# A change to a kernel

A Trainium2 kernel in Tile. Each change is traced through the code before it is run; then its result is given, and at the end why.

## The inputs

From the reference program:

~~~python
D_MODEL = 1024
BATCH = 1
SEQ = 1024
DEPTH = 1
DEC_BATCH = 1
DEC_SEQ = 32
PAST_LEN = 512
CHUNK = 64
CONV_W = 4
D_LRU = D_MODEL
LRU_HEADS = 8
LRU_BLOCK = D_LRU // LRU_HEADS
LRU_C = 8.0
D_SSD = D_MODEL
SSD_HEADS = 16
SSD_HEAD_DIM = D_SSD // SSD_HEADS
SSD_GROUPS = 2
SSD_HPG = SSD_HEADS // SSD_GROUPS
SSD_STATE = 128
D_XBC = D_SSD + 2 * SSD_GROUPS * SSD_STATE
D_MIX = D_LRU + D_SSD
IN_COLS = 2 * D_LRU + D_XBC + D_SSD + SSD_HEADS
EPS = 1e-6
kernel_name = "hawk_ssd_parallel_streaming_encoder_step"
_drawn_inputs = setup_inputs
def setup_inputs(seed: int = 0) -> dict:
    key = jax.random.key(seed)
    ks = jax.random.split(key, 32)
    nrm = lambda k, s, sc: jax.random.normal(k, s, jnp.float32) * sc
    a0 = jax.random.uniform(ks[20], (DEPTH, D_LRU), jnp.float32, 0.9, 0.999)
    dt0 = jnp.exp(jax.random.uniform(ks[21], (DEPTH, SSD_HEADS), jnp.float32,
                                     np.log(1e-3), np.log(1e-1)))
    return {
        'x_prompt': nrm(ks[0], (BATCH, SEQ, D_MODEL), 1.0),
        'x_sample': nrm(ks[1], (DEC_BATCH, DEC_SEQ, D_MODEL), 1.0),
        'c_prompt': nrm(ks[2], (BATCH, D_MODEL), 1.0),
        'c_sample': nrm(ks[3], (DEC_BATCH, D_MODEL), 1.0),
        'state_lru_conv': nrm(ks[4], (DEPTH, DEC_BATCH, CONV_W - 1, D_LRU), 1.0),
        'state_lru_h': nrm(ks[5], (DEPTH, DEC_BATCH, D_LRU), 1.0),
        'state_ssd_conv': nrm(ks[6], (DEPTH, DEC_BATCH, CONV_W - 1, D_XBC), 1.0),
        'state_ssd': nrm(ks[7], (DEPTH, DEC_BATCH, SSD_GROUPS, SSD_HPG, SSD_HEAD_DIM, SSD_STATE), 0.1),
        'norm_g': 1.0 + nrm(ks[8], (DEPTH, D_MODEL), 0.02),
        'w_ada': nrm(ks[9], (DEPTH, D_MODEL, 3 * D_MODEL), 0.5 * D_MODEL ** -0.5),
        'b_ada': nrm(ks[10], (DEPTH, 3 * D_MODEL), 0.01),
        'w_in': nrm(ks[11], (DEPTH, D_MODEL, IN_COLS), D_MODEL ** -0.5),
        'lru_conv_w': nrm(ks[12], (DEPTH, CONV_W, D_LRU), CONV_W ** -0.5),
        'lru_conv_b': nrm(ks[13], (DEPTH, D_LRU), 0.01),
        'lru_w_a': nrm(ks[14], (DEPTH, LRU_HEADS, LRU_BLOCK, LRU_BLOCK), LRU_BLOCK ** -0.5),
        'lru_b_a': nrm(ks[15], (DEPTH, D_LRU), 0.01),
        'lru_w_x': nrm(ks[16], (DEPTH, LRU_HEADS, LRU_BLOCK, LRU_BLOCK), LRU_BLOCK ** -0.5),
        'lru_b_x': nrm(ks[17], (DEPTH, D_LRU), 0.01),
        'lru_lambda': jnp.log(a0) - jnp.log1p(-a0),
        'ssd_conv_w': nrm(ks[18], (DEPTH, CONV_W, D_XBC), CONV_W ** -0.5),
        'ssd_conv_b': nrm(ks[19], (DEPTH, D_XBC), 0.01),
        'ssd_dt_bias': dt0 + jnp.log(-jnp.expm1(-dt0)),
        'ssd_a_log': jnp.log(jax.random.uniform(ks[22], (DEPTH, SSD_HEADS), jnp.float32, 1.0, 16.0)),
        'ssd_d': 1.0 + nrm(ks[23], (DEPTH, SSD_HEADS), 0.1),
        'ssd_norm_g': 1.0 + nrm(ks[24], (DEPTH, D_SSD), 0.02),
        'w_out': nrm(ks[25], (DEPTH, D_MIX, D_MODEL), D_MIX ** -0.5),
        'final_norm_g': 1.0 + nrm(ks[26], (D_MODEL,), 0.02),
    }
def setup_inputs(seed=0):
    import zlib
    import numpy as np
    out = dict(_drawn_inputs(seed))
    spreads = {}
    factors = {'lru_b_a': 26.518,
     'lru_b_x': 8.0,
     'ssd_conv_b': 3.297,
     'ssd_d': 8.0,
     'ssd_norm_g': 27.243,
     'final_norm_g': 7.664}
    for name, (base, spread) in spreads.items():
        noise = np.random.default_rng([zlib.crc32(name.encode()), seed]).standard_normal(out[name].shape)
        drawn = base * np.exp(spread * noise) if base else spread * noise
        out[name] = __import__('jax').numpy.asarray(drawn.astype(out[name].dtype))
    for name, factor in factors.items():
        out[name] = (out[name] * factor).astype(out[name].dtype)
    return out
~~~

## The kernel

This version passes the check below. Parts that the changes do not touch are left out, as marked.

~~~python
from contextlib import ExitStack
import concourse.bass as bass
import concourse.tile as tile
from concourse import mybir
from concourse._compat import with_exitstack
from concourse.masks import make_identity
F32 = mybir.dt.float32
F32R = mybir.dt.float32r
AF = mybir.ActivationFunctionType
OP = mybir.AluOpType
D = 1024
T = 1024
TS = 32
KT = 8
Q = 128
NCH = 8
TW = 1060
S0 = 1028
HW = 1058
RAW = TW + 3
EPS = 1e-6
BLK = ((0, 384), (384, 384), (768, 290))
OBLK = ((0, 384), (384, 384), (768, 292))
OW = 384
P_NG, P_BADA, P_LCW, P_LCB = 0, 8, 32, 64
P_BA, P_BX, P_LAM = 72, 80, 88
P_SCW, P_SCB, P_SD, P_SNG, P_FG = 96, 144, 156, 164, 172
P_LH, P_LCS, P_SCS = 180, 188, 212
P_DTB, P_ALOG = 248, 264
NPAR = 280
WARM = 8
@with_exitstack
def encoder_step(ctx: ExitStack, tc: tile.TileContext, a, o):
    nc = tc.nc
    PS = bass.MemoryType.PSUM
    left = tc.using_default_side("left")
    ctx.enter_context(left)
    const = ctx.enter_context(tc.tile_pool(name="const", bufs=1))
    wpool = ctx.enter_context(tc.tile_pool(name="wpool", bufs=2))
    psum = ctx.enter_context(tc.tile_pool(name="psum", bufs=4, space=PS))
    dram = ctx.enter_context(tc.tile_pool(name="dram", bufs=1, space=bass.MemoryType.DRAM))
    dma = nc.sync.dma_start
    def pbank(shape, name, tag="g"):
        return psum.tile(shape, F32, name=name, tag=tag)
    cT = const.tile([128, KT, 2], F32, name="cT")
    par = const.tile([128, NPAR], F32, name="par")
    def pc(base, i=0, n=1):
        return par[:, base + i:base + i + n]
    ident = const.tile([128, 128], F32, name="ident")
    ones = const.tile([128, 160], F32, name="ones")
    eps = const.tile([128, 1], F32, name="eps")
    ge = const.tile([128, 128], F32, name="ge")
    sel = const.tile([4, 2], F32, name="sel")
    def fetch_unit(src):
        raw = wpool.tile([128, KT, 128], F32, name="wraw", tag="wraw", bufs=3)
        dma(raw, src)
        return raw
    def split_unit(raw, pool=None, tag="", eng=nc.vector):
        hi = (pool or wpool).tile([128, KT, 128], F32R, name="whi", tag="whi" + tag, bufs=1 if pool else 3)
        nc.scalar.copy(hi, raw)
        lo = (pool or wpool).tile([128, KT, 128], F32R, name="wlo", tag="wlo" + tag, bufs=1 if pool else 3)
        eng.tensor_sub(lo, raw, hi.bitcast(F32))
        return hi, lo
    def load_unit(src):
        return split_unit(fetch_unit(src))
    sc = const.tile([128, KT, 2], F32, name="sc")
    cst = const.tile([128, KT, 4], F32R, name="cst")
    Acol = const.tile([128, KT, 2], F32, name="Acol")
    gate = const.tile([128, KT, 2], F32, name="gate")
    b1 = const.tile([128, KT], F32, name="b1")
    def ada_split(ps, w):
        for kk in range(KT):
            nc.tensor.matmul(ps, lhsT=cst[:, kk, :], rhs=w[0][:, kk, :], start=(kk == 0), stop=False)
            nc.tensor.matmul(ps, lhsT=cst[:, kk, :], rhs=w[1][:, kk, :], start=False, stop=(kk == KT - 1))
    def ada_columns(row, r, k0, n):
        pcol = pbank([128, n, 2], "ada_c")
        for i in range(n):
            nc.tensor.matmul(pcol[:, i, :], lhsT=row[0:r, (k0 + i) * 128:(k0 + i + 1) * 128], rhs=sel[0:r],
                             start=True, stop=True)
        return pcol
    with tc.using_default_side("right"):
        rpool = ctx.enter_context(tc.tile_pool(name="rpool", bufs=1))
    hpool_cm = tc.tile_pool(name="hpool", bufs=1)
    hpool = hpool_cm.__enter__()
    hhi = hpool.tile([128, KT, HW], F32R, name="hhi")
    hlo = hpool.tile([128, KT, HW], F32R, name="hlo")
    cpool_cm = tc.tile_pool(name="cpool", bufs=1)
    cpool = cpool_cm.__enter__()
    st_cm = tc.tile_pool(name="startup", bufs=1)
# ... lines 90 to 92 left out
    xrs = st.tile([128, 9], F32, name="xrs")
    def load_x(i):
        if i < 7:
            xtok[i] = st.tile([128, D], F32, name=f"xtok{i}")
        else:
            xtok[i] = cpool.tile([128, D], F32, name=f"xtok{i}", tag="u", bufs=2)
        dma(xtok[i][0:xtiles[i][1]], xtiles[i][0])
    def stat_x(i):
        r = xtiles[i][1]
        rs = xrs[0:r, i:i + 1]
        junk = cpool.tile([128, D], F32, name="junk", tag="zs", bufs=1)
        nc.scalar.activation(junk[0:r], xtok[i][0:r], AF.Square, accum_out=rs)
        nc.scalar.activation(rs, rs, AF.Sqrt, scale=1.0 / D, bias=eps[0:r])
    def norm_x(i):
        r = xtiles[i][1]
        rs = xrs[0:r, i:i + 1]
        nc.vector.reciprocal(rs, rs)
        nc.vector.tensor_scalar(xtok[i][0:r], xtok[i][0:r], rs, None, op0=OP.mult)
    def h_tile(g, k):
        c0 = BLK[g][0]
# ... lines 113 to 118 left out
        parts = [(0, off, 0)] if g < 2 else [(0, 256, 0), (256, 288, 1)]
        for (s, e, w) in parts:
            sl = slice(c0 + s, c0 + e)
            nc.scalar.activation(hhi[:, k, sl], ps[:, s:e], AF.Copy, scale=Acol[:, k, w:w + 1])
            nc.vector.scalar_tensor_tensor(hlo[:, k, sl], ps[:, s:e], Acol[:, k, w:w + 1],
                                           hhi[:, k, sl].bitcast(F32), op0=OP.mult, op1=OP.subtract)
    def mm_part(out, w, b, kk):
        hi, lo = w
        c0, n = BLK[b]
        hh = hhi[:, kk, c0:c0 + n]
        hl = hlo[:, kk, c0:c0 + n]
        nc.tensor.matmul(out, lhsT=hi[:, kk, :], rhs=hh, start=(kk == 0), stop=False)
        nc.tensor.matmul(out, lhsT=hi[:, kk, :], rhs=hl, start=False, stop=False)
        nc.tensor.matmul(out, lhsT=lo[:, kk, :], rhs=hh, start=False, stop=(kk == KT - 1))
    def mm_block(out, w, b):
        for kk in range(KT):
            mm_part(out, w, b, kk)
    EV = {0: ((0, 384, 0, 0),), 1: ((0, 384, 384, 0),), 2: ((0, 256, 768, 0), (256, 288, S0, 1))}
    def evacuate(dst, off, func, banks, P, order):
        sb = wpool.tile([128, 2], F32, name="sb", tag="sb", bufs=3)
        nc.vector.tensor_copy(sb[0:P], banks[2][0:P, 288:290])
        for b in order:
            for (s, e, d, w) in EV[b]:
                nc.scalar.activation(dst[0:P, off + d:off + d + e - s], banks[b][0:P, s:e], func,
                                     bias=sb[0:P, w:w + 1])
    def project(w, order=(2, 0, 1), banks=None):
        banks = dict(banks or {})
        for b in order:
            if b not in banks:
                banks[b] = pbank([128, BLK[b][1]], f"pj{b}", tag="main")
                mm_block(banks[b], w, b)
        return banks
    wdt = st.tile([128, KT, 16], F32, name="wdt")
    wd = st.tile([128, KT, 48], F32R, name="wd")
    dtp = st.tile([48, TW], F32, name="dtp")
    dsb = st.tile([48, 2], F32, name="dsb")
    srow = st.tile([4, D], F32, name="srow", tag="srow", bufs=1)
    shift = st.tile([128, KT, 2], F32, name="shift")
    bk_b0, bk_b1 = {}, {}
    def dt_part(pd, b, kk):
        c0, n = BLK[b]
        nc.tensor.matmul(pd, lhsT=wd[:, kk, :], rhs=hhi[:, kk, c0:c0 + n], start=(kk == 0), stop=False)
        nc.tensor.matmul(pd, lhsT=wd[:, kk, :], rhs=hlo[:, kk, c0:c0 + n], start=False, stop=(kk == KT - 1))
    def dt_out(pd, b):
        for (s, e, d, w) in EV[b]:
            nc.scalar.copy(dtp[:, d:d + e - s], pd[:, s:e])
    with tc.manual_schedule():
# ... lines 166 to 179 left out
        nc.vector.tensor_scalar(b1, pc(P_BADA, 8, 8), 1.0, None, op0=OP.add)
        def scale_columns(k):
            pcol = ada_columns(srow, 2, k, 4)
            ac = Acol[:, k:k + 4, :]
            nc.vector.tensor_add(ac, pcol, b1[:, k:k + 4, None].to_broadcast([128, 4, 2]))
            nc.vector.tensor_mul(ac, ac, pc(P_NG, k, 4)[:, :, None].to_broadcast([128, 4, 2]))
        for u in range(KT):
            raw = st.tile([128, KT, 128], F32, name="sraw", tag="sraw", bufs=4)
# ... lines 188 to 209 left out
        def sh_fetch():
            if len(shr) < len(seq):
                shr.append(fetch_unit(seq[len(shr)]))
        def sh_split(u):
            q = u if u < 5 else u + 1
            shw[u] = split_unit(shr[q], eng=nc.gpsimd if u % 3 == 0 else nc.vector)
            sh_fetch()
        def sh_mm(u):
            shp[u] = pbank([4, 128], "ada_s")
            ada_split(shp[u], shw.pop(u))
        def sh_row(u):
            nc.vector.tensor_copy(hrow[:, u * 128:(u + 1) * 128], shp.pop(u))
# ... lines 222 to 242 left out
        hrow = st.tile([4, D], F32, name="hrow", tag="srow", bufs=1)
# ... lines 244 to 296 left out
        for kk in range(KT):
# ... lines 298 to 304 left out
    dtv = const.tile([128, 9, 16], F32, name="dtv")
    nc.gpsimd.memset(dtv, -1.0e4)
    pt = pbank([128, 9, 48], "dtT")
    for c in range(9):
        t0, L = (c * 128, 128) if c < 8 else (S0, TS)
        nc.tensor.transpose(pt[0:L, c, :], dtp[:, t0:t0 + L], ident[0:48, 0:48])
    for (L, c0, n) in ((128, 0, 8), (32, 8, 1)):
# ... lines 312 to 314 left out
    dt_tm = const.tile([128, 9, 16], F32, name="dt_tm")
    w_tm = const.tile([128, 9, 16], F32, name="w_tm")
    dec_bc = const.tile([128, 10, 16], F32, name="dec_bc")
    sp8 = const.tile([128, 8], F32, name="sp8")
    sp8n = const.tile([128, 8], F32, name="sp8n")
    sp16n = const.tile([128, 8], F32, name="sp16n")
    dA_d = dram.tile([16, TW], F32, name="dA_d")
    E_d = dram.tile([16, TW], F32, name="E_d")
    cso = const.tile([128, 20, 2, 3], F32, name="cso")
    def to_raw(banks, unit, state, order=(2, 0, 1)):
        raw = cpool.tile([128, RAW], F32, name="raw", tag="raw", bufs=2)
        nc.gpsimd.memset(raw[:, 0:3], 0.0)
        nc.gpsimd.memset(raw[:, 1027:1028], 0.0)
        nc.gpsimd.tensor_copy(raw[:, 1028:1031], state)
        evacuate(raw, 3, AF.Identity, banks, 128, order)
        nc.gpsimd.tensor_copy(cso[:, unit, 0, :], raw[:, 1024:1027])
        nc.gpsimd.tensor_copy(cso[:, unit, 1, :], raw[:, 1060:1063])
        return raw
    def ssd_raw(banks, t, order=(2, 0, 1)):
        return to_raw(banks, 8 + t, par[:, P_SCS + 3 * t:P_SCS + 3 * t + 3], order)
    def lru_raw(banks, t):
        return to_raw(banks, t, par[:, P_LCS + 3 * t:P_LCS + 3 * t + 3])
    def conv(raw, wcol, bcol):
        u = cpool.tile([128, TW], F32, name="u", tag="u", bufs=2)
        nc.scalar.activation(u, raw[:, 3:3 + TW], AF.Identity, scale=wcol(3), bias=bcol)
        for k in range(3):
            nc.vector.scalar_tensor_tensor(u, raw[:, k:k + TW], wcol(k), u, op0=OP.mult, op1=OP.add)
        return u
    def ssd_conv(raw, t):
        return conv(raw, lambda k: pc(P_SCW, 12 * k + t), pc(P_SCB, t))
    ss_cm = tc.tile_pool(name="ssdc", bufs=1)
    st_cm.__exit__(None, None, None)
    scn = ss_cm.__enter__()
    CT = scn.tile([128, 2, TW], F32, name="CT")
    CBm = scn.tile([128, 2, TW], F32, name="CBm")
    B_tm = scn.tile([128, 2, 9, 128], F32, name="B_tm")
    mask = scn.tile([128, TW], F32, name="mask")
    nc.gpsimd.memset(mask, 1.0)
    nc.gpsimd.affine_select(out=mask[:, 0:T], in_=mask[:, 0:T], pattern=[[0, 8], [1, 128]],
                            compare_op=OP.is_gt, fill=0.0, base=0, channel_multiplier=-1)
    nc.gpsimd.affine_select(out=mask[:, S0:TW], in_=mask[:, S0:TW], pattern=[[1, 32]],
                            compare_op=OP.is_gt, fill=0.0, base=0, channel_multiplier=-1)
    nc.gpsimd.memset(CBm[:, :, T:TW], 0.0)
    yz_d = dram.tile([8, 128, TW], F32, name="yz_d")
    tw_cm = tc.tile_pool(name="ssdw", bufs=1)
    tw = tw_cm.__enter__()
    def softplus(buf, out, v, w):
        t1, t2, t3 = (buf[:, i * w:(i + 1) * w] for i in range(3))
        nc.scalar.activation(t1, v, AF.Abs)
        nc.scalar.activation(t1, t1, AF.Exp, scale=-1.0)
        nc.vector.tensor_scalar(t2, t1, 2.0, None, op0=OP.add)
        nc.vector.reciprocal(t2, t2)
        nc.vector.tensor_mul(t1, t1, t2)
        nc.vector.tensor_mul(t2, t1, t1)
        nc.vector.tensor_scalar(t3, t2, 1.0 / 17, 1.0 / 15, op0=OP.mult, op1=OP.add)
        for d in (13, 11, 9, 7, 5, 3, 1):
            nc.vector.tensor_mul(t3, t3, t2)
            nc.vector.tensor_scalar(t3, t3, 1.0 / d, None, op0=OP.add)
        nc.vector.scalar_tensor_tensor(t3, t1, 2.0, t3, op0=OP.mult, op1=OP.mult)
        nc.vector.scalar_tensor_tensor(out, v, 0.0, t3, op0=OP.max, op1=OP.add)
    def dt_chain():
        buf = tw.tile([128, TW], F32, name="dtbuf", tag="y", bufs=1)
        flat = [t.rearrange("p c h -> p (c h)") for t in (dt_tm, w_tm, dtv)]
        softplus(buf, flat[0], flat[2], 144)
        nega = buf[:, 0:16]
        nc.scalar.activation(nega, pc(P_ALOG, 0, 16), AF.Exp)
        nc.vector.tensor_scalar(nega, nega, -1.0, None, op0=OP.mult)
        dA = buf[:, 144:288]
        nc.vector.tensor_mul(dA.rearrange("p (c h) -> p c h", h=16), dt_tm, nega[:, None, :].to_broadcast([128, 9, 16]))
        ps = pbank([128, 2, 144], "cs")
        nc.tensor.matmul(ps[:, 0, :], lhsT=ge, rhs=dA, start=True, stop=True)
        nc.tensor.matmul(ps[:, 1, :], lhsT=ones[:, 0:128], rhs=dA, start=True, stop=True)
        Ee = buf[:, 288:432]
        cs = buf[:, 432:576]
# ... lines 389 to 392 left out
        nc.vector.tensor_mul(flat[1], cs, flat[0])
        nc.gpsimd.memset(dec_bc, 0.0)
        nc.scalar.activation(dec_bc[:, 1:8, :].rearrange("p c h -> p (c h)"), ps[:, 1, 16:128], AF.Exp)
        nc.scalar.activation(dec_bc[:, 9, :], ps[:, 1, 128:144], AF.Exp)
        rows = tw.tile([128, TW], F32, name="dtrows", tag="E", bufs=1)
        nc.gpsimd.memset(rows[:, 0:328], 0.0)
        for i, (t, dst) in enumerate(((dA, dA_d), (Ee, E_d))):
            o0 = 164 * i
            pt = pbank([128, 160], "dtT2")
            nc.tensor.transpose(pt[:, 0:128], t[:, 0:128], ident)
            nc.tensor.transpose(pt[0:16, 128:160], t[0:32, 128:144], ident[0:32, 0:32])
            nc.vector.tensor_copy(rows[:, o0:o0 + 128], pt[:, 0:128])
            nc.vector.tensor_copy(rows[0:16, o0 + 132:o0 + 164], pt[0:16, 128:160])
            for c in range(NCH):
                dma(dst[:, c * 128:(c + 1) * 128], rows[c * 16:(c + 1) * 16, o0:o0 + 128])
            dma(dst[:, T:TW], rows[0:16, o0 + 128:o0 + 164])
        lamn = tw.tile([128, 32], F32, name="lamn", tag="lamn", bufs=1)
        nc.vector.tensor_scalar(lamn[:, 0:8], pc(P_LAM, 0, 8), -1.0, None, op0=OP.mult)
        softplus(lamn[:, 8:32], sp8, lamn[:, 0:8], 8)
        nc.vector.tensor_scalar(sp8, sp8, 8.0, None, op0=OP.mult)
        nc.vector.tensor_scalar(sp8n, sp8, -1.0, None, op0=OP.mult)
        nc.vector.tensor_scalar(sp16n, sp8, -2.0, None, op0=OP.mult)
    def chunk_cols(c):
        return (c * Q, Q) if c < NCH else (S0, TS)
    BT = {}
    def b_post(g, banks, order):
        u = ssd_conv(ssd_raw(banks, 8 + g, order), 8 + g)
        bt = tw.tile([128, TW], F32, name="bt", tag="M", bufs=2)
        nc.scalar.activation(bt, u, AF.Silu)
        BT[g] = bt
        for cs_ in (range(0, 4), range(4, 8), range(8, 9)):
            n = len(cs_)
            pt = pbank([128, n, 128], "bT")
            for i, c in enumerate(cs_):
                c0, L = chunk_cols(c)
                nc.tensor.transpose(pt[0:L, i, :], bt[:, c0:c0 + L], ident)
            nc.scalar.copy(B_tm[0:L, g, cs_[0]:cs_[0] + n, :], pt[0:L])
    def c_post(g, banks):
        u = ssd_conv(ssd_raw(banks, 10 + g), 10 + g)
        nc.scalar.activation(CT[:, g, :], u, AF.Silu)
        for cs_ in (range(0, 4), range(4, 8), range(8, 9)):
            n = len(cs_)
            L = chunk_cols(cs_[0])[1]
            pt = pbank([128, n, L], "cb")
            for i, c in enumerate(cs_):
                c0, L = chunk_cols(c)
                nc.tensor.matmul(pt[0:L, i, :], lhsT=BT[g][:, c0:c0 + L], rhs=CT[:, g, c0:c0 + L],
                                 start=True, stop=True)
            c0 = chunk_cols(cs_[0])[0]
            dst = CBm[0:L, g, c0:c0 + n * L].rearrange("p (c l) -> p c l", l=L)
            nc.vector.tensor_mul(dst, pt[0:L], ge[0:L, None, 0:L].to_broadcast([L, n, L]))
    b_post(0, bk_b0, (0, 1, 2))
    b_post(1, project(wB1, (2, 0, 1), bk_b1), (0, 2, 1))
    dt_chain()
    for g in range(2):
        w = load_unit(a["w_in"][26 + g])
        c_post(g, project(w))
    ssqs = {}
    batches = (range(0, 4), range(4, 8), range(8, 9))
    def ssd_chain(j, bx):
        g = j // 4
        E = tw.tile([128, TW], F32, name="E", tag="E", bufs=1)
        for h in range(2):
            dma(E[64 * h:64 * h + 64, :], E_d[2 * j + h:2 * j + h + 1, :].to_broadcast([64, TW]))
        st0 = tw.tile([128, 128], F32, name="st0", tag="st0", bufs=2)
        dma(st0, a["s_ssd"][j])
        Ms = []
        for h in range(2):
            M = tw.tile([128, TW], F32, name="M", tag="M", bufs=2)
            dma(M, dA_d[2 * j + h:2 * j + h + 1, :].to_broadcast([128, TW]))
            nc.vector.tensor_tensor_scan(M, M, mask, 0.0, op0=OP.add, op1=OP.mult)
            nc.scalar.activation(M, M, AF.Exp)
            nc.vector.tensor_mul(M, M, CBm[:, g, :])
            Ms.append(M)
        xs = ssd_conv(bx, j)
        nc.scalar.activation(xs, xs, AF.Silu)
        xdt = tw.tile([128, 9, 2, 64], F32, name="xdt", tag="xdt", bufs=1)
        xw = tw.tile([128, 9, 2, 64], F32, name="xw", tag="xw", bufs=1)
        dS = tw.tile([128, 128, 10], F32, name="dS", tag="dS", bufs=1)
        dk = tw.tile([128, 128, 10], F32, name="dk", tag="dk", bufs=1)
        nc.gpsimd.tensor_copy(dS[:, :, 8], st0)
        nc.scalar.copy(dk.rearrange("p (h q) c -> p h q c", h=2),
                       dec_bc[:, :, 2 * j:2 * j + 2].rearrange("p c h -> p h c")[:, :, None, :]
                       .to_broadcast([128, 2, 64, 10]))
        for cs_ in batches:
            n = len(cs_)
            c0 = cs_[0]
            pt = pbank([128, n, 2, 64], "xsT")
            for i, c in enumerate(cs_):
                t0, L = chunk_cols(c)
                nc.tensor.transpose(pt[0:L, i].rearrange("p h q -> p (h q)"), xs[:, t0:t0 + L], ident)
            for (dst, tab) in ((xdt, dt_tm), (xw, w_tm)):
                nc.vector.tensor_mul(dst[0:L, c0:c0 + n], pt[0:L],
                                     tab[0:L, c0:c0 + n, 2 * j:2 * j + 2, None].to_broadcast([L, n, 2, 64]))
            pd = pbank([128, n, 128], "dS")
            for i, c in enumerate(cs_):
                nc.tensor.matmul(pd[:, i, :], lhsT=B_tm[0:L, g, c, :],
                                 rhs=xw[0:L, c].rearrange("p h q -> p (h q)"), start=True, stop=True)
            e0 = c0 if c0 < 8 else 9
            nc.scalar.copy(dS[:, :, e0:e0 + n].rearrange("p q c -> p c q"), pd)
        stt = dS
        nc.vector.tensor_tensor_scan(stt.rearrange("p q c -> p (q c)"), dk.rearrange("p q c -> p (q c)"),
                                     dS.rearrange("p q c -> p (q c)"), 0.0, op0=OP.mult, op1=OP.add)
        sfin = tw.tile([128, 2, 128], F32, name="sfin", tag="sfin", bufs=2)
        nc.gpsimd.tensor_copy(sfin[:, 0, :], stt[:, :, 7])
        nc.gpsimd.tensor_copy(sfin[:, 1, :], stt[:, :, 9])
        dma(o["new_ssd"][j], sfin)
        return xs, xdt, stt, Ms, E
    def ssd_out(j, xs, xdt, stt, Ms, E):
        g = j // 4
        y = tw.tile([128, TW], F32, name="y", tag="y", bufs=1)
        nc.gpsimd.memset(y[:, T:S0], 0.0)
        for cs_ in batches:
            t0, L = chunk_cols(cs_[0])
            n = len(cs_)
            yd = pbank([128, n, L], "yd")
            for i, c in enumerate(cs_):
                c0, L = chunk_cols(c)
                for h in range(2):
                    nc.tensor.matmul(yd[64 * h:64 * h + 64, i, :], lhsT=xdt[0:L, c, h, :],
                                     rhs=Ms[h][0:L, c0:c0 + L], start=True, stop=True)
            sl = slice(t0, t0 + n * L)
            nc.vector.scalar_tensor_tensor(y[:, sl], xs[:, sl], pc(P_SD, j), yd.rearrange("p c l -> p (c l)"),
                                           op0=OP.mult, op1=OP.add)
            prev = [c for c in cs_ if c > 0]
            yo = pbank([128, len(prev), L], "yo")
            for i, c in enumerate(prev):
                c0, L = chunk_cols(c)
                e = c - 1 if c < 8 else 8
                nc.tensor.matmul(yo[:, i, :], lhsT=stt[:, :, e], rhs=CT[:, g, c0:c0 + L], start=True, stop=True)
            sl = slice(chunk_cols(prev[0])[0], t0 + n * L)
            yf = yo.rearrange("p c l -> p (c l)")
            nc.vector.tensor_mul(yf, yf, E[:, sl])
            nc.vector.tensor_add(y[:, sl], y[:, sl], yf)
        return y
    def ssd_z(bz):
        zs = cpool.tile([128, TW], F32, name="zs", tag="zs", bufs=1)
        nc.gpsimd.memset(zs[:, T:S0], 0.0)
        evacuate(zs, 0, AF.Silu, bz, 128, (2, 0, 1))
        return zs
    def ssd_gate(j, y, zs):
        g = j // 4
        nc.vector.tensor_mul(y, y, zs)
        dma(yz_d[j], y)
        if j % 4 == 0:
            ssqs[g] = rpool.tile([128, TW], F32, name="ssq", tag="ssq", bufs=1)
            nc.scalar.activation(ssqs[g], y, AF.Square)
        else:
            nc.scalar.activation(zs, y, AF.Square)
            nc.vector.tensor_add(ssqs[g], ssqs[g], zs)
    rstd_d = dram.tile([2, TW], F32, name="rstd_d")
    def group_rstd(g):
        r1 = cpool.tile([1, TW], F32, name="r1", tag="zs", bufs=1)
        for (c0, n) in OBLK:
            ps = pbank([1, n], "gs")
            nc.tensor.matmul(ps, lhsT=ones[:, 0:1], rhs=ssqs[g][:, c0:c0 + n], start=True, stop=True)
            nc.scalar.activation(r1[:, c0:c0 + n], ps, AF.Sqrt, scale=1.0 / 512, bias=eps[0:1])
        s1 = dram.tile([1, TW], F32, name=f"std_d{g}")
        dma(s1, r1)
        q = cpool.tile([106, 10], F32, name="q10", tag="q10", bufs=1)
        dma(q, s1.rearrange("u (p f) -> (u p) f", f=10))
        nc.vector.reciprocal(q, q)
        dma(rstd_d[g:g + 1, :].rearrange("u (p f) -> (u p) f", f=10), q)
    gate_rows = {}
    def gate_row(k):
        ps = pbank([4, 128], "ada_s")
        ada_split(ps, load_unit(a["w_ada"][16 + k]))
        gate_rows[k] = wpool.tile([4, 128], F32, name="ada_row", tag="ada_row", bufs=2)
        nc.vector.tensor_copy(gate_rows[k], ps)
    def gate_column(k):
        pcol = ada_columns(gate_rows.pop(k), 4, 0, 1)
        nc.vector.tensor_scalar(gate[:, k, :], pcol[:, 0, :], pc(P_BADA, 16 + k), None, op0=OP.add)
    bx = ssd_raw(project(load_unit(a["w_in"][16])), 0)
    for j in range(8):
        parts = ssd_chain(j, bx)
        if j == 5:
            group_rstd(0)
        if j:
            ssd_gate(j - 1, y, zs)
        y = ssd_out(j, *parts)
        if j:
            gate_column(j - 1)
        bx = project(load_unit(a["w_in"][17 + j if j < 7 else 0]))
        bx = ssd_raw(bx, j + 1) if j < 7 else lru_raw(bx, 0)
        zs = ssd_z(project(load_unit(a["w_in"][28 + j])))
        gate_row(j)
    ssd_gate(7, y, zs)
    tw_cm.__exit__(None, None, None)
    ss_cm.__exit__(None, None, None)
    with tc.using_default_side("right"):
        ypool = ctx.enter_context(tc.tile_pool(name="ypool", bufs=1))
        y_lru = ypool.tile([128, KT, TW], F32, name="y_lru")
    nh = const.tile([128, 2, 8], F32, name="nh")
    lr_cm = tc.tile_pool(name="lru", bufs=1)
    lr = lr_cm.__enter__()
    LB = ((0, 354), (354, 354), (708, 352))
    def lru_chain(j, bx):
        wg = lr.tile([128, 256], F32, name="wg", tag="wg", bufs=1)
        dma(wg, a["w_gates"][j])
        gh = lr.tile([128, 256], F32R, name="gh", tag="gh", bufs=1)
        nc.scalar.copy(gh, wg)
        gl = lr.tile([128, 256], F32R, name="gl", tag="gl", bufs=1)
        nc.vector.tensor_sub(gl, wg, gh.bitcast(F32))
        u = conv(bx, lambda k: pc(P_LCW, 8 * k + j), pc(P_LCB, j))
        uh = lr.tile([128, TW], F32R, name="uh", tag="uh")
        nc.scalar.copy(uh, u)
        ul = lr.tile([128, TW], F32R, name="ul", tag="ul")
        nc.vector.tensor_sub(ul, u, uh.bitcast(F32))
        r = lr.tile([128, TW], F32, name="r", tag="r")
        ig = lr.tile([128, TW], F32, name="ig", tag="ig")
        for (w0, dst, bcol) in ((0, r, pc(P_BA, j)), (128, ig, pc(P_BX, j))):
            for (c0, n) in LB:
                ps = pbank([128, n], "gt")
                nc.tensor.matmul(ps, lhsT=gh[:, w0:w0 + 128], rhs=uh[:, c0:c0 + n], start=True, stop=False)
                nc.tensor.matmul(ps, lhsT=gh[:, w0:w0 + 128], rhs=ul[:, c0:c0 + n], start=False, stop=False)
                nc.tensor.matmul(ps, lhsT=gl[:, w0:w0 + 128], rhs=uh[:, c0:c0 + n], start=False, stop=True)
                nc.scalar.activation(dst[:, c0:c0 + n], ps, AF.Sigmoid, bias=bcol)
        at = lr.tile([128, TW], F32, name="at", tag="at")
        nc.scalar.activation(at, r, AF.Exp, scale=sp8n[:, j:j + 1])
        a2 = lr.tile([128, TW], F32, name="a2", tag="a2")
        nc.scalar.activation(a2, r, AF.Exp, scale=sp16n[:, j:j + 1])
        nc.scalar.activation(r, r, AF.Tanh, scale=sp8[:, j:j + 1])
        nc.vector.scalar_tensor_tensor(r, a2, 1.0, r, op0=OP.add, op1=OP.mult)
        nc.scalar.activation(r, r, AF.Sqrt)
        nc.vector.memset(r[:, 0:1], 1.0)
        nc.vector.tensor_mul(ig, ig, u)
        nc.vector.tensor_mul(ig, ig, r)
        h = lr.tile([128, TW], F32, name="h", tag="h")
        nc.vector.tensor_tensor_scan(h[:, 0:S0], at[:, 0:S0], ig[:, 0:S0], 0.0, op0=OP.mult, op1=OP.add)
        nc.vector.tensor_tensor_scan(h[:, S0:TW], at[:, S0:TW], ig[:, S0:TW], pc(P_LH, j),
                                     op0=OP.mult, op1=OP.add)
        nc.gpsimd.tensor_copy(nh[:, 0, j:j + 1], h[:, 1023:1024])
        nc.gpsimd.tensor_copy(nh[:, 1, j:j + 1], h[:, 1059:1060])
        return h
    for j in range(8):
        h = lru_chain(j, bx)
        if j == 1:
            group_rstd(1)
            gate_column(7)
        if j < 7:
            bx = lru_raw(project(load_unit(a["w_in"][j + 1])), j + 1)
        bg = project(load_unit(a["w_in"][8 + j]))
        yj = y_lru[:, j, :]
        nc.gpsimd.memset(yj[:, T:S0], 0.0)
        evacuate(yj, 0, AF.Silu, bg, 128, (2, 0, 1))
        nc.vector.tensor_mul(yj, yj, h)
    dma(o["new_conv"], cso)
    dma(o["new_h"], nh)
    lr_cm.__exit__(None, None, None)
    cpool_cm.__exit__(None, None, None)
    hpool_cm.__exit__(None, None, None)
    opa = ctx.enter_context(tc.tile_pool(name="opa", bufs=1))
    op = ctx.enter_context(tc.tile_pool(name="outp", bufs=1))
    for bi, (c0, n) in enumerate(OBLK):
        yh, yl = ((opa if bi % 2 == 0 else op).tile([128, 16, OW], F32R, name=f"y{i}", tag=f"y{i}") for i in "hl")
        rb = (ypool if bi == 0 else op).tile([128, 2, OW], F32, name="rb", tag="rb", bufs=1)
        for g in range(2):
            dma(rb[:, g, 0:n], rstd_d[g:g + 1, c0:c0 + n].to_broadcast([128, n]))
        for k in list(range(8, 16)) + list(range(8)):
            if k >= 8:
                src = ypool.tile([128, OW], F32, name="yz", tag="yz", bufs=2)[:, 0:n]
                dma(src, yz_d[k - 8, :, c0:c0 + n])
                nc.vector.scalar_tensor_tensor(src, src, pc(P_SNG, k - 8), rb[:, (k - 8) // 4, 0:n],
                                               op0=OP.mult, op1=OP.mult)
            else:
                src = y_lru[:, k, c0:c0 + n]
            nc.scalar.copy(yh[:, k, 0:n], src)
            eng = nc.gpsimd if bi == 0 and k < 7 else nc.vector
            eng.tensor_sub(yl[:, k, 0:n], src, yh[:, k, 0:n].bitcast(F32))
        ot = op.tile([128, KT, OW], F32, name="ot", tag="ot", bufs=1)
        scr = rpool.tile([128, TW], F32, name="scr", tag="ssq", bufs=1)
        acc = scr[:, 0:OW]
        rs = scr[:, OW:2 * OW]
        def out_mm(ps, w, half, ks):
            for kk in ks:
                k = half * 8 + kk
                first = half == 1 and kk == 0
                last = half == 0 and kk == KT - 1
                nc.tensor.matmul(ps, lhsT=w[0][:, kk, :], rhs=yh[:, k, 0:n], start=first, stop=False)
                nc.tensor.matmul(ps, lhsT=w[0][:, kk, :], rhs=yl[:, k, 0:n], start=False, stop=False)
                nc.tensor.matmul(ps, lhsT=w[1][:, kk, :], rhs=yh[:, k, 0:n], start=False, stop=last)
        def out_post(d, ps):
            xr = op.tile([128, OW], F32, name="xr", tag="xr", bufs=2)
            dma(xr[:, 0:n], a["xT"][d * 128:(d + 1) * 128, c0:c0 + n])
            m = min(n, S0 - c0)
            nc.vector.scalar_tensor_tensor(ot[:, d, 0:m], ps[:, 0:m], gate[:, d, 0:1], xr[:, 0:m],
# ... lines 679 to 684 left out
            else:
                sq = op.tile([128, OW], F32, name="osq", tag="osq", bufs=1)
                nc.scalar.activation(sq[:, 0:n], ot[:, d, 0:n], AF.Square)
                nc.vector.tensor_add(acc[:, 0:n], acc[:, 0:n], sq[:, 0:n])
        d0 = 0
        if bi == 0:
            pss = [pbank([128, n], "mix", tag="main") for d in range(2)]
            for d in range(2):
                out_mm(pss[d], load_unit(a["w_out"][d, 1]), 1, range(KT))
            ws = []
            for d in range(2):
                ws.append(load_unit(a["w_out"][d, 0]))
                out_mm(pss[d], ws[d], 0, range(KT - 1))
            for d in range(2):
                out_mm(pss[d], ws[d], 0, (KT - 1,))
                out_post(d, pss[d])
            d0 = 2
        for d in range(d0, KT):
            ps = pbank([128, n], "mix", tag="main")
            for half in (1, 0):
                out_mm(ps, load_unit(a["w_out"][d, half]), half, range(KT))
            out_post(d, ps)
        ps = pbank([128, n], "fs")
        nc.tensor.matmul(ps, lhsT=ones[:, 0:128], rhs=acc[:, 0:n], start=True, stop=True)
        nc.scalar.activation(rs[:, 0:n], ps, AF.Sqrt, scale=1.0 / D, bias=eps)
        nc.vector.reciprocal(rs[:, 0:n], rs[:, 0:n])
        for d in range(KT):
            nc.vector.scalar_tensor_tensor(ot[:, d, 0:n], ot[:, d, 0:n], pc(P_FG, d), rs[:, 0:n],
                                           op0=OP.mult, op1=OP.mult)
            dma(o["yT"][d * 128:(d + 1) * 128, c0:c0 + n], ot[:, d, 0:n])
_TC = {"schedule_with_timeline_sim": True}
def _lay_out(i):
    import numpy as np
    f = {k: np.asarray(v) for k, v in i.items()}
    a = {}
    def cols(v):
        return v.reshape(-1, 128).T
    def units(w):
        k, n = w.shape
        return w.reshape(k // 1024, 8, 128, n // 128, 128).transpose(3, 0, 2, 1, 4)
    a["cT"] = np.stack([f["c_prompt"][0].reshape(8, 128).T, f["c_sample"][0].reshape(8, 128).T], axis=-1)
    a["par"] = np.concatenate(
        [cols(f["norm_g"][0]), cols(f["b_ada"][0])]
        + [cols(f["lru_conv_w"][0, k]) for k in range(4)]
        + [cols(f[n][0]) for n in ("lru_conv_b", "lru_b_a", "lru_b_x", "lru_lambda")]
        + [cols(f["ssd_conv_w"][0, k]) for k in range(4)]
        + [cols(f["ssd_conv_b"][0]), cols(np.repeat(f["ssd_d"][0], 64)), cols(f["ssd_norm_g"][0]),
           cols(f["final_norm_g"]), cols(f["state_lru_h"][0, 0])]
        + [f["state_lru_conv"][0, 0].reshape(3, 8, 128).transpose(2, 1, 0).reshape(128, 24),
           f["state_ssd_conv"][0, 0].reshape(3, 12, 128).transpose(2, 1, 0).reshape(128, 36),
           np.tile(f["ssd_dt_bias"], (128, 1)), np.tile(f["ssd_a_log"], (128, 1))], axis=1)
    a["x_prompt"] = f["x_prompt"][0]
    a["x_sample"] = f["x_sample"][0]
    xT = np.zeros((1024, TW), f["x_prompt"].dtype)
    xT[:, 0:T] = f["x_prompt"][0].T
    xT[:, S0:TW] = f["x_sample"][0].T
    a["xT"] = xT
    a["w_ada"] = units(f["w_ada"][0])[:, 0]
    a["w_in"] = units(f["w_in"][0][:, 0:4608])[:, 0]
    a["w_dt"] = f["w_in"][0][:, 4608:4624].reshape(8, 128, 16).transpose(1, 0, 2)
    a["w_out"] = units(f["w_out"][0])
    a["w_gates"] = np.concatenate([f["lru_w_a"][0], f["lru_w_x"][0]], axis=-1)
    a["s_ssd"] = f["state_ssd"][0, 0].reshape(8, 128, 128).transpose(0, 2, 1)
    return {k: np.ascontiguousarray(v) for k, v in a.items()}
_OUTS = {"yT": (1024, TW), "new_ssd": (8, 128, 2, 128), "new_conv": (128, 20, 2, 3), "new_h": (128, 2, 8)}
def _unpack(r):
    import numpy as np
    yT, ns, ncv, nh = r["yT"], r["new_ssd"], r["new_conv"], r["new_h"]
    def c(v):
        return np.ascontiguousarray(v)
    out = [c(yT[:, 0:T].T)[None], c(yT[:, S0:TW].T)[None]]
    for s in range(2):
        lc = ncv[:, 0:8, s, :].transpose(2, 1, 0).reshape(1, 1, 3, 1024)
# ... lines 758 to 760 left out
        out += [c(lc), c(lh), c(sc), c(sn)]
    return tuple(out)
def kernel(**inputs):
    import numpy as _np
# ... lines 765 to 767 left out
    from concourse.bass_utils import run_bass_kernel_spmd as _run
    nc = _bacc.Bacc("TRN2", target_bir_lowering=False, num_devices=1)
    arrays, a, o = {}, {}, {}
    for name, v in _lay_out(inputs).items():
        arrays[f"in_{name}_dram"] = v
        a[name] = nc.dram_tensor(f"in_{name}_dram", v.shape, _mybir.dt.from_np(v.dtype), kind="ExternalInput").ap()
    for name, shape in _OUTS.items():
        o[name] = nc.dram_tensor(f"out_{name}_dram", shape, F32, kind="ExternalOutput").ap()
    with _tile.TileContext(nc, **_TC) as tc:
        encoder_step(tc, a, o)
    r = _run(nc, [arrays], core_ids=[0])
    return _unpack({name: _np.asarray(r.results[0][f"out_{name}_dram"]) for name in _OUTS})
~~~

## The check

Each version is built for the chip and then run in the instruction-level simulator with its race detector on. The run must end, and the outputs must be finite and agree with the reference within bounds. A version can fail by a data race, a semaphore race, a deadlock, NaN or inf, wrong values, a read of memory that it has not written, or a refusal by the build. The simulator fills memory that was never written with NaN and refuses most reads of bytes that still belong to an earlier tile. Tile gives a tile its slot at its first write; tiles of one tag take their slots in the order in which the code first writes them, while other ready work may be reordered; a deadlock over slots is found when the kernel is built. The race detector takes semaphore waits and drains, with what follows from them, as order. Queue order serves between TensorE's matmuls and transposes, except in the row-tile case below; on another engine it does not order a compute instruction's write after an earlier compute instruction's read, whatever the distance. It also counts as data races, when nothing orders them, two engines on one PSUM bank and 32-partition quadrant, reads included; two matmuls from different row tiles of one tiling mode into one bank and quadrant; and two Pool instructions in which different Q7 cores both read or both write the same 16 partitions, the cores being counted from each operand's start partition. A wait on an engine's compute instruction covers its earlier compute instructions. Most reads of SBUF or PSUM bytes last written under another tensor's name are refused, padding included.

## Change 1, to the kernel above

~~~diff
--- before.py
+++ after.py
@@ -449,25 +449,38 @@
         c_post(g, project(w))
     ssqs = {}
     batches = (range(0, 4), range(4, 8), range(8, 9))
-    def ssd_chain(j, bx):
-        g = j // 4
+    def ssd_decay(j):
         E = tw.tile([128, TW], F32, name="E", tag="E", bufs=1)
         for h in range(2):
             dma(E[64 * h:64 * h + 64, :], E_d[2 * j + h:2 * j + h + 1, :].to_broadcast([64, TW]))
-        st0 = tw.tile([128, 128], F32, name="st0", tag="st0", bufs=2)
-        dma(st0, a["s_ssd"][j])
         Ms = []
         for h in range(2):
             M = tw.tile([128, TW], F32, name="M", tag="M", bufs=2)
             dma(M, dA_d[2 * j + h:2 * j + h + 1, :].to_broadcast([128, TW]))
             nc.vector.tensor_tensor_scan(M, M, mask, 0.0, op0=OP.add, op1=OP.mult)
+            Ms.append(M)
+        for M in Ms:
             nc.scalar.activation(M, M, AF.Exp)
-            nc.vector.tensor_mul(M, M, CBm[:, g, :])
-            Ms.append(M)
-        xs = ssd_conv(bx, j)
-        nc.scalar.activation(xs, xs, AF.Silu)
+            nc.vector.tensor_mul(M, M, CBm[:, j // 4, :])
+        return Ms, E
+    def ssd_tokens(j, xs):
         xdt = tw.tile([128, 9, 2, 64], F32, name="xdt", tag="xdt", bufs=1)
         xw = tw.tile([128, 9, 2, 64], F32, name="xw", tag="xw", bufs=1)
+        for cs_ in batches:
+            n = len(cs_)
+            c0 = cs_[0]
+            pt = pbank([128, n, 2, 64], "xsT")
+            for i, c in enumerate(cs_):
+                t0, L = chunk_cols(c)
+                nc.tensor.transpose(pt[0:L, i].rearrange("p h q -> p (h q)"), xs[:, t0:t0 + L], ident)
+            for (dst, tab) in ((xw, w_tm), (xdt, dt_tm)):
+                nc.vector.tensor_mul(dst[0:L, c0:c0 + n], pt[0:L],
+                                     tab[0:L, c0:c0 + n, 2 * j:2 * j + 2, None].to_broadcast([L, n, 2, 64]))
+        return xdt, xw
+    def ssd_states(j, xw):
+        g = j // 4
+        st0 = tw.tile([128, 128], F32, name="st0", tag="st0", bufs=2)
+        dma(st0, a["s_ssd"][j])
         dS = tw.tile([128, 128, 10], F32, name="dS", tag="dS", bufs=1)
         dk = tw.tile([128, 128, 10], F32, name="dk", tag="dk", bufs=1)
         nc.gpsimd.tensor_copy(dS[:, :, 8], st0)
@@ -476,30 +489,21 @@
                        .to_broadcast([128, 2, 64, 10]))
         for cs_ in batches:
             n = len(cs_)
-            c0 = cs_[0]
-            pt = pbank([128, n, 2, 64], "xsT")
-            for i, c in enumerate(cs_):
-                t0, L = chunk_cols(c)
-                nc.tensor.transpose(pt[0:L, i].rearrange("p h q -> p (h q)"), xs[:, t0:t0 + L], ident)
-            for (dst, tab) in ((xdt, dt_tm), (xw, w_tm)):
-                nc.vector.tensor_mul(dst[0:L, c0:c0 + n], pt[0:L],
-                                     tab[0:L, c0:c0 + n, 2 * j:2 * j + 2, None].to_broadcast([L, n, 2, 64]))
             pd = pbank([128, n, 128], "dS")
             for i, c in enumerate(cs_):
+                L = chunk_cols(c)[1]
                 nc.tensor.matmul(pd[:, i, :], lhsT=B_tm[0:L, g, c, :],
                                  rhs=xw[0:L, c].rearrange("p h q -> p (h q)"), start=True, stop=True)
-            e0 = c0 if c0 < 8 else 9
+            e0 = cs_[0] if cs_[0] < 8 else 9
             nc.scalar.copy(dS[:, :, e0:e0 + n].rearrange("p q c -> p c q"), pd)
-        stt = dS
-        nc.vector.tensor_tensor_scan(stt.rearrange("p q c -> p (q c)"), dk.rearrange("p q c -> p (q c)"),
+        nc.vector.tensor_tensor_scan(dS.rearrange("p q c -> p (q c)"), dk.rearrange("p q c -> p (q c)"),
                                      dS.rearrange("p q c -> p (q c)"), 0.0, op0=OP.mult, op1=OP.add)
         sfin = tw.tile([128, 2, 128], F32, name="sfin", tag="sfin", bufs=2)
-        nc.gpsimd.tensor_copy(sfin[:, 0, :], stt[:, :, 7])
-        nc.gpsimd.tensor_copy(sfin[:, 1, :], stt[:, :, 9])
+        nc.gpsimd.tensor_copy(sfin[:, 0, :], dS[:, :, 7])
+        nc.gpsimd.tensor_copy(sfin[:, 1, :], dS[:, :, 9])
         dma(o["new_ssd"][j], sfin)
-        return xs, xdt, stt, Ms, E
-    def ssd_out(j, xs, xdt, stt, Ms, E):
-        g = j // 4
+        return dS
+    def ssd_diag(j, xs, xdt, Ms):
         y = tw.tile([128, TW], F32, name="y", tag="y", bufs=1)
         nc.gpsimd.memset(y[:, T:S0], 0.0)
         for cs_ in batches:
@@ -514,17 +518,20 @@
             sl = slice(t0, t0 + n * L)
             nc.vector.scalar_tensor_tensor(y[:, sl], xs[:, sl], pc(P_SD, j), yd.rearrange("p c l -> p (c l)"),
                                            op0=OP.mult, op1=OP.add)
+        return y
+    def ssd_off(j, y, stt, E):
+        for cs_ in batches:
             prev = [c for c in cs_ if c > 0]
+            t0, L = chunk_cols(prev[0])
             yo = pbank([128, len(prev), L], "yo")
             for i, c in enumerate(prev):
                 c0, L = chunk_cols(c)
                 e = c - 1 if c < 8 else 8
-                nc.tensor.matmul(yo[:, i, :], lhsT=stt[:, :, e], rhs=CT[:, g, c0:c0 + L], start=True, stop=True)
-            sl = slice(chunk_cols(prev[0])[0], t0 + n * L)
+                nc.tensor.matmul(yo[:, i, :], lhsT=stt[:, :, e], rhs=CT[:, j // 4, c0:c0 + L], start=True, stop=True)
+            sl = slice(t0, t0 + len(prev) * L)
             yf = yo.rearrange("p c l -> p (c l)")
             nc.vector.tensor_mul(yf, yf, E[:, sl])
             nc.vector.tensor_add(y[:, sl], y[:, sl], yf)
-        return y
     def ssd_z(bz):
         zs = cpool.tile([128, TW], F32, name="zs", tag="zs", bufs=1)
         nc.gpsimd.memset(zs[:, T:S0], 0.0)
@@ -562,21 +569,45 @@
     def gate_column(k):
         pcol = ada_columns(gate_rows.pop(k), 4, 0, 1)
         nc.vector.tensor_scalar(gate[:, k, :], pcol[:, 0, :], pc(P_BADA, 16 + k), None, op0=OP.add)
-    bx = ssd_raw(project(load_unit(a["w_in"][16])), 0)
+    def ssd_x(j, raw):
+        u = ssd_conv(raw, j)
+        nc.scalar.activation(u, u, AF.Silu)
+        return u
+    def begin(w, banks, b):
+        banks[b] = pbank([128, BLK[b][1]], f"pj{b}", tag="main")
+        mm_block(banks[b], w, b)
+    xs = ssd_x(0, ssd_raw(project(load_unit(a["w_in"][16])), 0))
+    gate_row(0)
+    xdt, xw = ssd_tokens(0, xs)
+    Ms, E = ssd_decay(0)
+    stt = ssd_states(0, xw)
     for j in range(8):
-        parts = ssd_chain(j, bx)
+        y = ssd_diag(j, xs, xdt, Ms)
+        wx = load_unit(a["w_in"][17 + j if j < 7 else 0])
+        banks = {}
+        begin(wx, banks, 2)
+        ssd_off(j, y, stt, E)
+        banks = project(wx, (2, 0, 1), banks)
+        if j < 7:
+            xs = ssd_x(j + 1, ssd_raw(banks, j + 1))
+        else:
+            bx = lru_raw(banks, 0)
+        wz = load_unit(a["w_in"][28 + j])
+        banks = {}
+        begin(wz, banks, 2)
+        begin(wz, banks, 0)
+        gate_column(j)
+        if j < 7:
+            xdt, xw = ssd_tokens(j + 1, xs)
+        begin(wz, banks, 1)
+        zs = ssd_z(banks)
         if j == 5:
             group_rstd(0)
-        if j:
-            ssd_gate(j - 1, y, zs)
-        y = ssd_out(j, *parts)
-        if j:
-            gate_column(j - 1)
-        bx = project(load_unit(a["w_in"][17 + j if j < 7 else 0]))
-        bx = ssd_raw(bx, j + 1) if j < 7 else lru_raw(bx, 0)
-        zs = ssd_z(project(load_unit(a["w_in"][28 + j])))
-        gate_row(j)
-    ssd_gate(7, y, zs)
+        if j < 7:
+            gate_row(j + 1)
+            Ms, E = ssd_decay(j + 1)
+            stt = ssd_states(j + 1, xw)
+        ssd_gate(j, y, zs)
     tw_cm.__exit__(None, None, None)
     ss_cm.__exit__(None, None, None)
     with tc.using_default_side("right"):
@@ -586,18 +617,20 @@
     lr_cm = tc.tile_pool(name="lru", bufs=1)
     lr = lr_cm.__enter__()
     LB = ((0, 354), (354, 354), (708, 352))
-    def lru_chain(j, bx):
+    def lru_in(j, bx):
+        u = conv(bx, lambda k: pc(P_LCW, 8 * k + j), pc(P_LCB, j))
+        uh = lr.tile([128, TW], F32R, name="uh", tag="uh")
+        nc.scalar.copy(uh, u)
+        ul = lr.tile([128, TW], F32R, name="ul", tag="ul")
+        nc.vector.tensor_sub(ul, u, uh.bitcast(F32))
         wg = lr.tile([128, 256], F32, name="wg", tag="wg", bufs=1)
         dma(wg, a["w_gates"][j])
         gh = lr.tile([128, 256], F32R, name="gh", tag="gh", bufs=1)
         nc.scalar.copy(gh, wg)
         gl = lr.tile([128, 256], F32R, name="gl", tag="gl", bufs=1)
         nc.vector.tensor_sub(gl, wg, gh.bitcast(F32))
-        u = conv(bx, lambda k: pc(P_LCW, 8 * k + j), pc(P_LCB, j))
-        uh = lr.tile([128, TW], F32R, name="uh", tag="uh")
-        nc.scalar.copy(uh, u)
-        ul = lr.tile([128, TW], F32R, name="ul", tag="ul")
-        nc.vector.tensor_sub(ul, u, uh.bitcast(F32))
+        return u, uh, ul, gh, gl
+    def lru_gates(j, u, uh, ul, gh, gl):
         r = lr.tile([128, TW], F32, name="r", tag="r")
         ig = lr.tile([128, TW], F32, name="ig", tag="ig")
         for (w0, dst, bcol) in ((0, r, pc(P_BA, j)), (128, ig, pc(P_BX, j))):
@@ -607,6 +640,8 @@
                 nc.tensor.matmul(ps, lhsT=gh[:, w0:w0 + 128], rhs=ul[:, c0:c0 + n], start=False, stop=False)
                 nc.tensor.matmul(ps, lhsT=gl[:, w0:w0 + 128], rhs=uh[:, c0:c0 + n], start=False, stop=True)
                 nc.scalar.activation(dst[:, c0:c0 + n], ps, AF.Sigmoid, bias=bcol)
+        return r, ig
+    def lru_scan(j, u, r, ig):
         at = lr.tile([128, TW], F32, name="at", tag="at")
         nc.scalar.activation(at, r, AF.Exp, scale=sp8n[:, j:j + 1])
         a2 = lr.tile([128, TW], F32, name="a2", tag="a2")
@@ -624,13 +659,17 @@
         nc.gpsimd.tensor_copy(nh[:, 0, j:j + 1], h[:, 1023:1024])
         nc.gpsimd.tensor_copy(nh[:, 1, j:j + 1], h[:, 1059:1060])
         return h
+    ins = lru_in(0, bx)
     for j in range(8):
-        h = lru_chain(j, bx)
+        gates = lru_gates(j, *ins)
+        u = ins[0]
+        if j < 7:
+            bx = lru_raw(project(load_unit(a["w_in"][j + 1])), j + 1)
+        h = lru_scan(j, u, *gates)
         if j == 1:
             group_rstd(1)
-            gate_column(7)
         if j < 7:
-            bx = lru_raw(project(load_unit(a["w_in"][j + 1])), j + 1)
+            ins = lru_in(j + 1, bx)
         bg = project(load_unit(a["w_in"][8 + j]))
         yj = y_lru[:, j, :]
         nc.gpsimd.memset(yj[:, T:S0], 0.0)
@@ -689,8 +728,10 @@
         d0 = 0
         if bi == 0:
             pss = [pbank([128, n], "mix", tag="main") for d in range(2)]
-            for d in range(2):
-                out_mm(pss[d], load_unit(a["w_out"][d, 1]), 1, range(KT))
+            ws = [load_unit(a["w_out"][d, 1]) for d in range(2)]
+            for kk in range(KT):
+                for d in range(2):
+                    out_mm(pss[d], ws[d], 1, (kk,))
             ws = []
             for d in range(2):
                 ws.append(load_unit(a["w_out"][d, 0]))
@@ -712,7 +753,7 @@
             nc.vector.scalar_tensor_tensor(ot[:, d, 0:n], ot[:, d, 0:n], pc(P_FG, d), rs[:, 0:n],
                                            op0=OP.mult, op1=OP.mult)
             dma(o["yT"][d * 128:(d + 1) * 128, c0:c0 + n], ot[:, d, 0:n])
-_TC = {"schedule_with_timeline_sim": True}
+_TC = {"schedule_with_timeline_sim": False}
 def _lay_out(i):
     import numpy as np
     f = {k: np.asarray(v) for k, v in i.items()}
~~~

### Trace

1. The hunks in order.
 - `ssd_chain` is split into `ssd_decay` (tags `E`, `M`), `ssd_tokens` (`xdt`, `xw`, PSUM `xsT`) and `ssd_states` (`st0`, `dS`, `dk`, `sfin`, PSUM `dS`).
 - `ssd_out` is split into `ssd_diag` (tag `y`, PSUM `yd`) and `ssd_off` (PSUM `yo`).
 - The SSD loop gains `ssd_x` and `begin` (PSUM tag `main`). It now calls `ssd_gate(j, y, zs)` at the end of trip j, and `group_rstd(0)` after `zs = ssd_z(banks)` in trip 5.
 - `lru_chain` becomes `lru_in`, `lru_gates` and `lru_scan`. `gate_column(7)` moves into the SSD loop.
 - The first output block interleaves two accumulation groups over `kk`.
 - `_TC` turns the timeline simulation off.

2. `ssd_decay`. Can both `M` tiles be live before either is multiplied? `M` has `bufs=2`, and `M(j)` is last read in `ssd_diag(j)`, written in the code before `ssd_decay(j+1)`. `E(j)` is last read by `nc.vector.tensor_mul(yf, yf, E[:, sl])` in `ssd_off(j)`, also earlier. `CBm[:, j // 4, :]` is the same group index as before. Two slots cover the two heads.

3. `ssd_tokens` and `ssd_states`. `xw` feeds only the state matmuls, and `ssd_states(j)` comes before `ssd_tokens(j+1)` in the code, so one slot is enough. `xdt(j)` is read in `ssd_diag(j)`, ahead of `ssd_tokens(j+1)`. For the last batch `L = chunk_cols(8)[1]` = 32 and `e0` = 9, as in the old code. `dS` column 8 comes from `st0`; columns 0 to 7 and 9 come from the copies of `pd`. All ten are written before the scan.

4. `ssd_off` slices. Batch 0: `prev` = 1, 2, 3, `t0` = 128, length 384, giving columns 128 to 512. Batch 1: 512 to 1024. Batch 2: 1028 to 1060. The old end `t0 + n * L` gave 512, 1024 and 1060. These agree.

5. `begin` and `project`. In a trip, `wx` takes banks 2, 0, 1 and is evacuated before `wz` takes banks 2, 0, 1; `main` has four slots. `project` skips bank 2, already in `banks`. Weight units: `wx`, `wz` and the gate row fit three slots, each read before the next reuse. Token transposes between `begin` calls use tag `g`. `gate_row(0)` is before the loop and `gate_column(j)` always follows `gate_row(j)`. Nothing is left open here.

6. The single-slot tags that cross trips: `y`, `zs` (`bufs=1`), and `ssq` in `rpool` (`bufs=1`). The order of the old code around group 1 was: trip 5 runs `group_rstd(0)`, then `ssd_gate(4, ...)`. The read of `ssqs[0]` therefore preceded the tile `ssqs[1]`. In the new order, trip 4 ends with `ssd_gate(4, y, zs)`, and trip 5 later runs `group_rstd(0)`.

7. By hand. Trip 0: `ssd_gate(0)` takes `j % 4 == 0` and writes `ssqs[0]` in the one `ssq` slot. Trips 1 to 3 add to it. Trip 4: `g` = 1 and `ssqs[g] = rpool.tile([128, TW], F32, name="ssq", tag="ssq", bufs=1)`, first written by `nc.scalar.activation(ssqs[g], y, AF.Square)`. The slot must be released by `ssqs[0]`. But `ssqs[0]` is still to be read by `rhs=ssqs[g][:, c0:c0 + n]` in `group_rstd(0)`, in trip 5. The release of a tile depends on all of its accessors, so the activation of gate 4 waits for three matmuls that stand later in the code.

8. Could the scheduler pull those three matmuls forward, since ready work may be reordered? Their inputs `ssqs[0]` and `ones` are ready. Their output is `pbank([1, n], "gs")` with the default tag `g`, four slots, whose first writes keep code order. Between gate 4 and the first `gs` tile the code writes, of tag `g`: three `yd(5)`, three `yo(5)`, one `ada_c` and three `xsT(6)`. That is ten tiles in four slots, so the `gs` tiles need `yd(5)` to be released.

9. What releases `yd(5)`? Its reader is `nc.vector.scalar_tensor_tensor(y[:, sl], xs[:, sl], pc(P_SD, j), yd...)`, which writes `y(5)`. Tag `y` has `bufs=1`, and `y(5)` is first written by `nc.gpsimd.memset(y[:, T:S0], 0.0)`. That slot belongs to `y(4)`, which is read by `nc.scalar.activation(ssqs[1], y, AF.Square)`, the very instruction that waits in step 7.

10. The cycle is closed: gate 4's activation waits for the `ssq` slot, held by `ssqs[0]` until the `gs` matmuls; those wait for `g` banks behind `yd(5)`; `yd(5)` waits for `y(5)`; `y(5)` waits for `y(4)`, held by gate 4's activation. Permitted reordering does not break it, because every link is a slot link or a data dependency.

11. A second place in the same call: `r1` in `group_rstd(0)` uses tag `zs`, `bufs=1`, after `zs(5)` has been written and before `ssd_gate(5, y, zs)` reads it. Code order alone would make `r1` wait for later readers. Gate 5 does not read `r1`, so reordering could run gate 5 ahead; taken alone this one is only possible, and it is secondary.

12. `lru_in`, `lru_gates`, `lru_scan`. `uh` and `ul` have one slot; both are last read in `lru_gates(j)`, before `lru_in(j+1)`. `u` has two slots, and `u(j)` is last read in `lru_scan(j)`, before the next convolution. `r` and `ig` are last read in `lru_scan(j)`, before `lru_gates(j+1)`. `group_rstd(1)` runs with no live `zs` tile, the last being used in `ssd_gate(7)`.

13. The output interleave. `pss[0]` and `pss[1]` are separate `main` tiles, so separate banks. The PSUM page of the Trainium skill says `first_mm` clears bits over the bank that holds the output, so the alternating groups do not clear each other. The two half-1 weight units and the first half-0 unit fill three slots; the fourth waits for matmuls already ahead of it. This part is sound.

14. Weighing. The cycle of steps 7 to 10 exists on every schedule that keeps the first-write order of tags, and it is met when slots are assigned at build time, before any value is computed. The `_TC` change alters only how the scheduling is timed, and the Trainium skill does not say more about it. The forecast is a deadlock over the `ssq`, `y` and `g` slots, found when the kernel is built.

Verdict before the run: it deadlocks (chance of passing: 3 in 100).

### Result

The version deadlocked.

~~~text
DeadlockException: Deadlock detected!
Tile y_3114 (needed by I-3115, InstMemset from kernel.py::508) is waiting for a slot of tag 'y' (without tag= or offset=, a tile's tag is its name) of pool 'ssdw' (bufs=1); all of that tag's slots are held by y_2792.
Tile dS_3424 (needed by I-3426, InstTensorCopy from kernel.py::486) is waiting for a slot of tag 'dS' (without tag= or offset=, a tile's tag is its name) of pool 'ssdw' (bufs=1); all of that tag's slots are held by dS_3086.
Tile E_3409 (needed by I-3410, InstDMACopy from kernel.py::455) is waiting for a slot of tag 'E' (without tag= or offset=, a tile's tag is its name) of pool 'ssdw' (bufs=1); all of that tag's slots are held by E_3071.
Tile ssq_3112 (needed by I-3113, InstActivation from kernel.py::546) is waiting for a slot of tag 'ssq' (without tag= or offset=, a tile's tag is its name) of pool 'rpool' (bufs=1); all of that tag's slots are held by ssq_1824.
Tile dk_3747 (needed by I-3749, InstTensorCopy from kernel.py::487) is waiting for a slot of tag 'dk' (without tag= or offset=, a tile's tag is its name) of pool 'ssdw' (bufs=1); all of that tag's slots are held by dk_3425.
Tile M_3734 (needed by I-3735, InstDMACopy from kernel.py::459) is waiting for a slot of tag 'M' (without tag= or offset=, a tile's tag is its name) of pool 'ssdw' (bufs=2); all of that tag's slots are held by M_3412, M_3415.
Tile yo_3177 (needed by I-3178, InstMatmult from kernel.py::530) is waiting for a slot of tag 'g' of pool 'psum' (bufs=4); all of that tag's slots are held by yd_3116, yd_3126, yd_3136, yo_3171.
Tile raw_4144 (needed by I-4145, InstMemset from kernel.py::326) is waiting for a slot of tag 'raw' (without tag= or offset=, a tile's tag is its name) of pool 'cpool' (bufs=2); all of that tag's slots are held by raw_3576, raw_3898.
[cut]
~~~

## Trying a fix

Steps 6 to 10 found it. `ssq_3112` waits on `ssq_1824`, `y_3114` on `y_2792`, and `yo_3177` on `yd_3116`, `yd_3126`, `yd_3136`, `yo_3171`; the message is cut. `group_rstd(0)` must precede `ssd_gate(4, y, zs)`; directly after gate 3, `r1` also meets no live `zs`.

~~~diff
--- before.py
+++ after.py
@@ -602,6 +602,4 @@
         begin(wz, banks, 1)
         zs = ssd_z(banks)
-        if j == 5:
-            group_rstd(0)
         if j < 7:
             gate_row(j + 1)
@@ -609,4 +607,6 @@
             stt = ssd_states(j + 1, xw)
         ssd_gate(j, y, zs)
+        if j == 3:
+            group_rstd(0)
     tw_cm.__exit__(None, None, None)
     ss_cm.__exit__(None, None, None)
~~~

After gate 3, `ssqs[0]` is complete; its three matmuls now precede gate 4's new `ssq` tile and every `yd` tile of trips 4 and 5. `r1` falls between `zs(3)`'s last use and `zs(4)`, so code order alone satisfies both single-slot tags. No tile or space is added. The three `gs` tiles fit four `g` slots. The remaining risk is a fault that the build stop hid, perhaps in the reordered LRU part or the changed scheduling mode. Chance of passing: 87 in 100.

The patched version passed the check.

The run confirms the cure under the check, though not on a chip: `group_rstd(0)` reads `ssqs[0]` before gate 4 writes `ssqs[1]`. The change's split and interleaving stay; only the call's place in trip 5 is given up. "must precede" is too strong: a second `ssq` slot would also cut the link, if SBUF had room; that was not tried. The printed code shows no further place to mend.

## Why change 1 failed

A tile's slot is released after its last use, and tiles of one tag are first written in code order. The second rule comes from the check's text; the first is the premise of step 7, and the held slots in the message agree with both. In the original kernel `group_rstd(0)` stood before `ssd_gate(j - 1, y, zs)` in trip 5, so the last read of `ssqs[0]` came before the slot was wanted again.

On a chip. The build stops while the instructions are being ordered, so no program exists and nothing reaches a chip.

The trace in hindsight. The forecast was right. Step 7 decided it, and steps 8 to 10, which close the cycle, hold, the count of ten `g` tiles included. As tiles to be released, step 8 names only the three `yd(5)` tiles, which fill three of the four `g` slots. The message shows `yo_3171` in the fourth; it cannot be released either, because its reader `nc.vector.tensor_add(y[:, sl], y[:, sl], yf)` writes `y(5)`. Step 6's list of single-slot tags is incomplete: `E`, `xdt`, `xw`, `dS` and `dk` also have one slot and are written again in trips 0 to 6. Steps 2 and 3 check the slots of the first three; those of `dS` and `dk` go unchecked, but each one's last reader stands before the next first write in the code.

Step 11's doubt, `r1` in tag `zs` behind `zs(5)`, is not named in the printed message. The original kernel had the same order, `r1` behind the live `zs(4)` in trip 5, and passed, so that order does not by itself deadlock. The patched version does not have it: there `group_rstd(0)` runs at the end of trip 3, after gate 3 has finished with `zs(3)` and before `ssd_z` writes `zs(4)`.

Step 14's statement that `_TC` alters only how the scheduling is timed is a guess about the builder. The patched version leaves the changed setting in place and passes, so the setting alone does not cause the deadlock.

To carry over. When a change moves a tile's first write earlier or a use of a tile later, check the tag's slots, one or several: the tile whose slot the first write takes must have no use that itself waits, through data or through slots of other tags, for that first write.
